# A change to a kernel

A Trainium2 kernel in raw Bass. Each change is traced through the code before it is run; then its result is given, and at the end why.

## The inputs

From the reference program:

~~~python
D_MODEL = 1024
BATCH = 1
SEQ = 512
DEPTH = 1
DEC_BATCH = 1
DEC_SEQ = 1024
PAST_LEN = 128
GRID_W = 64
HEAD_DIM = 64
N_Q_HEADS = 8
N_KV_HEADS = 2
Q_PER_KV = N_Q_HEADS // N_KV_HEADS
ATTN_WIDTH = N_Q_HEADS * HEAD_DIM
KV_WIDTH = N_KV_HEADS * HEAD_DIM
POOL_WINDOWS = (2, 4, 8, 16)
N_POOL_GROUPS = len(POOL_WINDOWS)
POOL_WIDTH = D_MODEL - ATTN_WIDTH
POOL_GROUP_DIM = POOL_WIDTH // N_POOL_GROUPS
MIX_WIDTH = ATTN_WIDTH + POOL_WIDTH
IN_WIDTH = ATTN_WIDTH + 2 * KV_WIDTH + POOL_WIDTH
D_FF = 4 * D_MODEL
Q_BLOCK = 128
ROPE_THETA = 10000.0
EPS = 1e-6
kernel_name = "hymba_attn_pool_encoder"
_drawn_inputs = setup_inputs
def setup_inputs(seed: int = 0) -> dict:
    key = jax.random.key(seed)
    ks = jax.random.split(key, 13)
    f32 = jnp.float32
    def nrm(k, shape, scale):
        return jax.random.normal(k, shape, f32) * scale
    return {
        "x_prompt": nrm(ks[0], (BATCH, SEQ, D_MODEL), 1.0),
        "x_sample": nrm(ks[1], (DEC_BATCH, DEC_SEQ, D_MODEL), 1.0),
        "norm1_g": 1.0 + nrm(ks[2], (DEPTH, D_MODEL), 0.05),
        "w_in": nrm(ks[3], (DEPTH, D_MODEL, IN_WIDTH), D_MODEL ** -0.5),
        "q_norm_g": 1.0 + nrm(ks[4], (DEPTH, HEAD_DIM), 0.05),
        "k_norm_g": 1.0 + nrm(ks[5], (DEPTH, HEAD_DIM), 0.05),
        "w_pool": nrm(ks[6], (DEPTH, N_POOL_GROUPS, POOL_GROUP_DIM, POOL_GROUP_DIM), POOL_GROUP_DIM ** -0.5),
        "pool_scale": 1.0 + nrm(ks[7], (DEPTH, POOL_WIDTH), 0.1),
        "w_out": nrm(ks[8], (DEPTH, MIX_WIDTH, D_MODEL), MIX_WIDTH ** -0.5),
        "norm2_g": 1.0 + nrm(ks[9], (DEPTH, D_MODEL), 0.05),
        "w_up": nrm(ks[10], (DEPTH, D_MODEL, D_FF), D_MODEL ** -0.5),
        "w_down": nrm(ks[11], (DEPTH, D_FF, D_MODEL), D_FF ** -0.5),
    }
def setup_inputs(seed=0):
    import zlib
    import numpy as np
    out = dict(_drawn_inputs(seed))
    spreads = {}
    factors = {'q_norm_g': 8.0, 'k_norm_g': 8.0}
    for name, (base, spread) in spreads.items():
        noise = np.random.default_rng([zlib.crc32(name.encode()), seed]).standard_normal(out[name].shape)
        drawn = base * np.exp(spread * noise) if base else spread * noise
        out[name] = __import__('jax').numpy.asarray(drawn.astype(out[name].dtype))
    for name, factor in factors.items():
        out[name] = (out[name] * factor).astype(out[name].dtype)
    return out
~~~

## The kernel

This version passes the check below. Parts that the changes do not touch are left out, as marked.

~~~python
from contextlib import ExitStack
import numpy as np
import concourse.bass as bass
from concourse import mybir
ALU = mybir.AluOpType
ACT = mybir.ActivationFunctionType
AX = mybir.AxisListType
F32 = mybir.dt.float32
F32R = mybir.dt.float32r
P = 128
D = 1024
KT = D // P
HEAD = 64
NQ, NKV = 8, 2
# ... lines 15 to 17 left out
QKVW = ATT + 2 * NKV * HEAD
GROUPS = 4
WINDOWS = (2, 4, 8, 16)
INW = QKVW + GROUPS * P
SEQ_P, SEQ_S = 512, 1024
T = SEQ_P + SEQ_S
TT = T // P
# ... lines 25 to 29 left out
PAD = 8
# ... lines 31 to 35 left out
SEQS = ((0, SEQ_P), (SEQ_P, SEQ_S))
UP0 = (0, SEQ_P + 2 * PAD)
UPW = T + 4 * PAD
def hybrid_layer(nc, x, g1, w_in, gqk, w_pool, pool_scale, w_out, g2, w_up, w_down,
                 ident_d, rope_d, edge_d, y):
    with ExitStack() as ctx:
        def sem(name):
            return ctx.enter_context(nc.semaphore(name))
        def at(name, off, shape, dt=F32):
            return nc.alloc_sbuf_tensor_at(name, [P] + shape, dt, offset=BASE + off)
        BASE = 640
        ident = at("ident", 0, [P])
        edge = at("edge", 512, [GROUPS, 2 * PAD])
        pscale = at("pscale", 768, [GROUPS])
        ssx = at("ssx", 800, [1])
        rsx = at("rsx", 832, [1])
# ... lines 52 to 60 stand in the diff
        epsqk = at("epsqk", 1280, [NQK])
        M = 1536
        X = M
        concat = at("concat", X, [KT, T])
        h2hi = at("h2hi", X, [KT, T], F32R)
        g1b = at("g1b", X, [D])
        gqkb = at("gqkb", X + 4096, [NQK, HEAD])
        rope = at("rope", X + 6656, [2, 2, HEAD])
        qn = at("qn", X + 8704, [NQK, HEAD])
# ... lines 70 to 73 left out
        R = X + 24576 + 4 * GROUPS * UPW
        QT = at("QT", R, [5, T])
        wraw = at("wraw", R, [KT, INW])
        V = at("V", R + 30720, [TT, NKV, 2 * HEAD], F32R)
        S = R + 43008
        wihi = at("wihi", S, [KT, INW], F32R)
        wilo = at("wilo", S + 40960, [KT, INW], F32R)
        hThi = at("hThi", S + 81920, [2, KT, 256], F32R)
        hTlo = at("hTlo", S + 81920 + 16384, [2, KT, 256], F32R)
        W = S + 114688
        xin = at("xin", W, [2, D])
        xs = at("xs", W + 8192, [D])
        qk = at("qk", W + 12288, [NQK, HEAD])
# ... lines 87 to 105 stand in the diff
        wolo = at("wolo", R2 + 32768, [KT, D], F32R)
        C = R2 + 65536
        chi = at("chi", C, [2, KT, P], F32R)
        clo = at("clo", C + 8192, [2, KT, P], F32R)
        xs2 = at("xs2", C + 16384, [D])
        g2b = at("g2b", C + 20480, [D])
        x2in = at("x2in", C + 49152, [2, D])
        yacc = at("yacc", R2, [TT, D])
        wdhi = at("wdhi", R2 + 49152, [FT, D], F32R)
# ... lines 115 to 123 left out
        ps = ctx.enter_context(nc.psum_tensor("ps", [P, 8, 512], F32))
        psw = ps[:].rearrange("p b c -> p (b c)")
# ... lines 126 to 160 left out
        win_step = sem("win_step")
# ... lines 162 to 165 left out
        k_dup = [sem("k_dup0"), sem("k_dup1")]
        vg_done = sem("vg_done")
        q_hi = sem("q_hi")
        q_lo = sem("q_lo")
        s_done = sem("s_done")
        max_done = sem("max_done")
        exp_done = sem("exp_done")
        inv_done = sem("inv_done")
        norm_done = sem("norm_done")
        pT_done = sem("pT_done")
# ... lines 176 to 182 stand in the diff
        wp_lo = sem("wp_lo")
        d_hi = sem("d_hi")
        d_lo = sem("d_lo")
# ... lines 186 to 215 left out
        hid_hi_done = sem("hid_hi_done")
        hid_lo_done = sem("hid_lo_done")
        down_done = sem("down_done")
# ... lines 219 to 253 stand in the diff
            pair, idx = pair + (idx + ahead) // s.per, (idx + ahead) % s.per
            if isinstance(pair, int) and pair >= NQ // 2:
                if s.n == 1:
                    return None
# ... lines 258 to 263 stand in the diff
            g, b = m // NB, m % NB
            s = min(b, 1)
            return g, b, pool_pos(s) + b * 512 - SEQS[s][0]
        def pool_pos(s):
            return UP0[s] + PAD
        @block.sync
        def _(sp):
            sp.dma_start(xin[:, 0], x[0:P]).then_inc(x_in[0], 16)
            sp.dma_start(g1b[:], g1.partition_broadcast(P)).then_inc(const_in, 16)
            sp.dma_start(ident[:], ident_d).then_inc(const_in, 16)
# ... lines 274 to 281 left out
            def load_x(t, i):
                sp.wait_ge(xs_done, t - 1)
                sp.dma_start(xin[:, i], x[bass.ds(t * P, P)]).then_inc(x_in[i], 16)
# ... lines 285 to 300 left out
            for seg, (c0, n) in enumerate(SEQS):
                for ready, kx in ((k_hi, KA), (k_lo, KB)):
                    sp.wait_ge(ready, seg + 1)
                    for kv in range(NKV):
                        a, b = kv * 64, (1 - kv) * 64
# ... lines 306 to 313 stand in the diff
            sp.wait_ge(wo_lo, KT)
            for i in range(2):
                sp.dma_start(x2in[:, i], x[i * P:(i + 1) * P]).then_inc(x2_in[i], 16)
            sp.dma_start(wuraw[:], w_up[0]).then_inc(wu_in, 16)
            with sp.Fori(0, TT // 2 - 1) as h:
                t = h * 2
                for i in range(2):
                    sp.wait_ge(x2_done, t + i + 1)
                    sp.dma_start(y[bass.ds((t + i) * P, P)], x2in[:, i]).then_inc(x2_stored[i], 16)
                for i in range(2):
                    sp.wait_ge(x2_stored[i], t * 8 + 16)
                    sp.wait_ge(xs2_done, t + i + 1)
                    sp.dma_start(x2in[:, i], x[bass.ds((t + i + 2) * P, P)]).then_inc(x2_in[i], 16)
# ... lines 327 to 351 left out
        def _(pe):
# ... lines 353 to 362 left out
            def project_qkv(t, i):
# ... lines 364 to 367 left out
                for out, c0, c1 in ((ps[:, 2, :], 0, 512), (ps[:, 3, 0:QKVW - 512], 512, QKVW)):
                    for k in range(KT):
                        if i == 0 and c0 == 0:
                            pe.wait_ge(wi_lo, k + 1)
                        mm = three(out, hThi[:, buf, k, tok:tok + P], hTlo[:, buf, k, tok:tok + P],
                                   wihi[:, k, c0:c1], wilo[:, k, c0:c1], k == 0, k == KT - 1)
                mm.then_inc(qkv_done, 1)
            def project_u(p, buf):
                pe.wait_ge(u_saved, p)
                for g in range(GROUPS):
                    c0 = QKVW + g * P
                    for k in range(KT):
                        mm = three(ps[:, 4 + g // 2, (g % 2) * 256:(g % 2) * 256 + 256],
                                   wihi[:, k, c0:c0 + P], wilo[:, k, c0:c0 + P],
                                   hThi[:, buf, k, :], hTlo[:, buf, k, :], k == 0, k == KT - 1)
                mm.then_inc(u_done, 1)
            def transpose_qk(t, i):
                pe.wait_ge(rope_done, t + 1)
                pe.wait_ge(qkT_saved, t)
                for j in range(5):
                    mm = pe.transpose(psw[:, 3072 + j * P:3072 + (j + 1) * P],
                                      roped[:, i % 2, 2 * j:2 * j + 2].rearrange("p h d -> p (h d)"), ident[:])
                mm.then_inc(qkT_done, 1)
# ... lines 391 to 401 left out
            transpose_x(0)
            transpose_x(1)
            with pe.Fori(0, NB - 1) as n:
# ... lines 405 to 462 stand in the diff
                pe.wait_ge(d_lo, m + 1)
                if m >= 4:
                    pe.wait_ge(*z_saver(m - 4))
                three(ps[:, m % 4], wphi[:, g], wplo[:, g], dhi[:, m % 2], dlo[:, m % 2],
                      True, True).then_inc(z_done, 1)
            def project_out(t, i):
                pe.wait_ge(c_lo, t + 1)
                if not isinstance(t, int) or t >= 2:
                    pe.wait_ge(x2_done, t - 1)
                for h in range(2):
                    for k in range(KT):
                        mm = three(ps[:, 2 * i + h], chi[:, i, k], clo[:, i, k],
                                   wohi[:, k, h * 512:(h + 1) * 512], wolo[:, k, h * 512:(h + 1) * 512],
                                   k == 0, k == KT - 1)
                mm.then_inc(out_done, 1)
            def transpose_x2(t):
                pe.wait_ge(xs2_done, t + 1)
                pe.wait_ge(h2_lo, t)
                for k in range(KT):
                    mm = pe.transpose(psw[:, 2048 + k * P:2048 + (k + 1) * P], xs2[:, k * P:(k + 1) * P], ident[:])
                mm.then_inc(xT2_done, 1)
# ... lines 484 to 493 left out
            def up_block(c, b):
# ... lines 495 to 497 left out
                for f in range(FT):
# ... lines 499 to 501 left out
                    for k in range(KT):
                        mm = three(ps[:, 6 + f], wuhi[:, k, f * P:(f + 1) * P], wulo[:, k, f * P:(f + 1) * P],
# ... lines 504 to 533 left out
        def _(act):
            def copy(out, in_, **kw):
                return act.activation(out, in_, ACT.Copy, **kw)
# ... lines 537 to 558 left out
            def project_block(n, last):
                for i in range(4):
# ... lines 561 to 574 left out
                    if i % 2:
                        p = n * 2 + i // 2
                        act.wait_ge(u_done, p + 1)
                        copy(up[:, :, bass.ds(p * 256 + PAD + 2 * PAD * ((n + 1) // 2), 256)],
                             psw[:, 2048:3072].rearrange("p (g c) -> p g c", g=GROUPS)).then_inc(u_saved, 1)
# ... lines 580 to 587 left out
            def split_k(seg):
                c0, n = SEQS[seg]
                for kv in range(NKV):
                    a = kv * 64
                    ins = copy(KA[a:a + 64, kv, c0:c0 + n], QT[a:a + 64, 4, c0:c0 + n])
                ins.then_inc(k_hi, 1)
# ... lines 594 to 649 stand in the diff
                g, b, c0 = unit_columns(m)
                if m >= 2:
# ... lines 652 to 658 stand in the diff
                if m + 1 < GROUPS * NB:
                    split_d(m + 1)
                if m < KT:
                    copy(wohi[:, m], woraw[:, m]).then_inc(wo_hi, 1)
                if m % 3 == 0:
                    g, b, _ = unit_columns(m)
                    act.wait_ge(z_done, m + 1)
                    copy(concat[:, 4 + g, b * 512:(b + 1) * 512], ps[:, m % 4], scale=pscale[:, g:g + 1]
                         ).then_inc(z_act, 1)
            def split_c(t, i):
                if not isinstance(t, int) or t >= 2:
                    act.wait_ge(out_done, t - 1)
                copy(chi[:, i], concat[:, :, bass.ds(t * P, P)]).then_inc(c_hi, 1)
            def square_x2(t, i):
# ... lines 673 to 675 left out
                act.activation(psw[:, 3072:4096], x2in[:, i], ACT.Square, accum_out=ssx[:]).then_inc(ss2_done, 1)
            def split_h2(t):
                act.wait_ge(xT2_done, t + 1)
                copy(h2hi[:, :, bass.ds(t * P, P)], psw[:, 2048:3072].rearrange("p (k c) -> p k c", k=KT)
                     ).then_inc(h2_hi, 1)
            def split_wu(c):
                act.wait_ge(wu_in, 16 * c + 16)
                act.wait_ge(up_done, FT * NB * c)
# ... lines 684 to 690 stand in the diff
            split_wu(0)
            with act.Fori(0, TT // 2 - 1) as h2:
# ... lines 693 to 700 left out
            def hidden(c, b):
                for f in range(FT):
# ... lines 703 to 706 left out
                    act.activation(relu[:], ps[:, 6 + f], ACT.Relu).then_inc(relu_done, 1)
                    act.wait_ge(relu_done, n + 1)
                    act.activation(hid_hi[:, b, f], relu[:], ACT.Square).then_inc(hid_hi_done, 1)
            def mlp_chunk(c, last):
# ... lines 711 to 713 left out
                copy(wdhi[:], wdraw[:]).then_inc(wd_hi, 1)
# ... lines 715 to 722 left out
        def _(dve):
            def minus(out, a, b):
                return dve.tensor_tensor(out, a, b.bitcast(F32), ALU.subtract)
# ... lines 726 to 750 left out
            def project_block(n, last):
                for i in range(4):
# ... lines 753 to 769 left out
                    dve.tensor_tensor(qn[:], qn[:], gqkb[:], ALU.mult).then_inc(qg_done, 1)
# ... lines 771 to 774 left out
                    dve.tensor_tensor(r, qn[:], rope[:, i % 2, 0].unsqueeze(1).to_broadcast([P, NQK, HEAD]),
                                      ALU.mult).then_inc(cos_done, 1)
                    dve.wait_ge(cos_done, t + 1)
                    dve.wait_ge(sin_done, t + 1)
                    dve.tensor_tensor(r, r, qsin[:], ALU.add).then_inc(rope_done, 1)
            with dve.Fori(0, NB - 1) as n:
                project_block(n, False)
            project_block(NB - 1, True)
            def split_k(seg):
                c0, n = SEQS[seg]
                dve.wait_ge(k_hi, seg + 1)
                for kv in range(NKV):
                    a = kv * 64
# ... lines 788 to 855 stand in the diff
                if m < KT:
                    dve.wait_ge(wo_hi, m + 1)
                    minus(wolo[:, m], woraw[:, m], wohi[:, m]).then_inc(wo_lo, 1)
                if m % 3:
                    g, b, _ = unit_columns(m)
                    dve.wait_ge(z_done, m + 1)
                    dve.tensor_scalar(concat[:, 4 + g, b * 512:(b + 1) * 512], ps[:, m % 4],
                                      pscale[:, g:g + 1], None, ALU.mult).then_inc(z_dve, 1)
            def split_c(t, i):
                dve.wait_ge(c_hi, t + 1)
                minus(clo[:, i], concat[:, :, bass.ds(t * P, P)], chi[:, i]).then_inc(c_lo, 1)
# ... lines 867 to 876 left out
            def split_h2(t):
                dve.wait_ge(h2_hi, t + 1)
                minus(h2lo[:, :, bass.ds(t * P, P)], psw[:, 2048:3072].rearrange("p (k c) -> p k c", k=KT),
                      h2hi[:, :, bass.ds(t * P, P)]).then_inc(h2_lo, 1)
# ... lines 881 to 930 left out
        def _(pool):
# ... lines 932 to 952 left out
            def project_block(n, last):
                for i in range(4):
# ... lines 955 to 966 left out
                    for to in range(2):
                        ins = pool.tensor_tensor(o4[:, :, :, to], q4[:, :, :, 1 - to],
# ... lines 969 to 974 left out
            steps = [(s, g, m) for s in range(2) for g in range(GROUPS) for m in range(g + 2)]
            def window_step(k):
                s, g, m = steps[k]
                n, w = SEQS[s][1], WINDOWS[g]
                if k:
                    pool.wait_ge(win_step, k)
                if m <= g:
                    size = n + 2 * PAD - (2 << m) + 1
                    src = up[:, g, UP0[s]:UP0[s] + n + 2 * PAD] if m == 0 else sw[:, (m + 1) % 2]
                    pool.tensor_tensor(sw[:, m % 2, 0:size], src[:, 0:size], src[:, 1 << m:(1 << m) + size],
                                       ALU.add).then_inc(win_step, 1)
                    return
                first = PAD - w // 2
                sums = sw[:, g % 2, first:first + n]
                for e, part in enumerate((sums[:, 0:PAD], sums[:, n - PAD:n])):
                    ins = pool.tensor_tensor(part, part, edge[:, g, e * PAD:(e + 1) * PAD], ALU.mult)
                ins.then_inc(win_edge, 1)
                pool.wait_ge(win_edge, s * GROUPS + g + 1)
                pool.tensor_scalar(sums, sums, 1.0 / w, 1.0, ALU.mult, ALU.mult).then_inc(win_done, 1)
                pool.wait_ge(win_done, s * GROUPS + g + 1)
                c0 = pool_pos(s)
# ... lines 996 to 1019 stand in the diff
                pool.tensor_tensor(dlo[:, m % 2], up[:, g, c0:c0 + 512], dhi[:, m % 2].bitcast(F32),
                                   ALU.subtract).then_inc(d_lo, 1)
# ... lines 1022 to 1026 left out
            pool.tensor_scalar(g2b[:], g2b[:], D ** 0.5, 1.0, ALU.mult, ALU.mult).then_inc(g2_scaled, 1)
# ... lines 1028 to 1034 left out
    for _, n in SEQS:
# ... lines 1036 to 1080 left out
~~~

## The check

Each version is built for the chip and then run in the instruction-level simulator with its race detector on. The run must end, and the outputs must be finite and agree with the reference within bounds. A version can fail by a data race, a semaphore race, a deadlock, NaN or inf, wrong values, a read of memory that it has not written, or a refusal by the build. The simulator fills memory that was never written with NaN and refuses most reads of bytes that still belong to an earlier tile.

## Change 1, to the kernel above

~~~diff
--- before.py
+++ after.py
@@ -52,9 +52,9 @@
         ssqk = at("ssqk", 864, [NQK])
         rsqk = at("rsqk", 928, [NQK])
         mexp = at("mexp", 992, [NQK])
-        nmax = at("nmax", 1056, [2, 4])
-        rsum = at("rsum", 1088, [2, 4])
-        rinv = at("rinv", 1120, [2, 4])
+        nmax = at("nmax", 1344, [2, 8])
+        rsum = at("rsum", 1408, [2, 8])
+        rinv = at("rinv", 1472, [2, 8])
         msx = at("msx", 1152, [1])
         msqk = at("msqk", 1184, [NQK])
         epsx = at("epsx", 1248, [1])
@@ -87,19 +87,20 @@
         qksq = at("qksq", W + 14848, [NQK, HEAD])
         KA = at("KA", S, [NKV, T], F32R)
         KB = at("KB", S + 12288, [NKV, T], F32R)
-        prob = at("prob", S + 24576, [2, 4, SEQ_S])
-        pThi = at("pThi", S + 57344, [2, 512], F32R)
-        pTlo = at("pTlo", S + 61440, [2, 512], F32R)
-        Qs = at("Qs", S + 65536, [2, 512], F32R)
-        Vg = at("Vg", S + 69632, [SEQ_S // P, 2 * HEAD], F32R)
-        half_o = at("half_o", S + 73728, [512])
-        sw = at("sw", S + 75776, [2, SEQ_S + 2 * PAD])
-        wp_raw = at("wp_raw", S + 84224, [GROUPS, P])
-        wphi = at("wphi", S + 86272, [GROUPS, P], F32R)
-        wplo = at("wplo", S + 88320, [GROUPS, P], F32R)
-        dhi = at("dhi", S + 90368, [2, 512], F32R)
-        dlo = at("dlo", S + 94464, [2, 512], F32R)
-        woraw = at("woraw", S + 98560, [KT, D])
+        prob = at("prob", S + 24576, [2, 4, 1024])
+        pThi = at("pThi", S + 57344, [4, 512], F32R)
+        pTlo = at("pTlo", S + 65536, [4, 512], F32R)
+        Qs = at("Qs", S + 73728, [4, 512], F32R)
+        Vg = at("Vg", S + 81920, [SEQ_S // P, 2 * HEAD], F32R)
+        o_full = at("o_full", S + 86016, [2, 512])
+        o_part = at("o_part", S + 90112, [512])
+        sw = at("sw", S + 92160, [2, SEQ_S + 2 * PAD])
+        woraw = at("woraw", S + 100480, [KT, D])
+        wp_raw = at("wp_raw", S, [GROUPS, P])
+        wphi = at("wphi", S + 2048, [GROUPS, P], F32R)
+        wplo = at("wplo", S + 4096, [GROUPS, P], F32R)
+        dhi = at("dhi", S + 79872, [2, 512], F32R)
+        dlo = at("dlo", S + 83968, [2, 512], F32R)
         h2lo = at("h2lo", R, [KT, T], F32R)
         R2 = R + 49152
         wohi = at("wohi", R2, [KT, D], F32R)
@@ -176,7 +177,8 @@
         pT_hi = sem("pT_hi")
         pT_lo = sem("pT_lo")
         pv_done = sem("pv_done")
-        o_half = sem("o_half")
+        o_copied = sem("o_copied")
+        o_moved = [sem("o_moved0"), sem("o_moved1")]
         o_saved = sem("o_saved")
         wp_in = sem("wp_in")
         wp_hi = sem("wp_hi")
@@ -219,35 +221,30 @@
         acc_done = sem("acc_done")
         y_out = sem("y_out")
         block = ctx.enter_context(nc.Block())
+        STEPS, GRP = 8, 4
         class Seq:
-            def __init__(self, n, jobs_before, tiles_before, groups_before):
+            def __init__(self, n):
                 self.n = n
                 self.start, self.len = SEQS[n]
-                self.nk = self.len // 512
-                self.nkt = self.len // P
-                self.jobs = [(qb, half) for qb in range(self.nk) for half in range(2)]
-                self.per = len(self.jobs)
-                self.j0 = jobs_before
-                self.t0 = tiles_before
-                self.group = 2 // self.nk
-                self.groups = 4 // self.group
-                self.g0 = groups_before
+                self.per = 1 if n == 0 else 4
+                self.tiles = 1024 // self.len
+                self.halves = 2 if n == 0 else 1
+                self.kts = self.len // P
             def job(self, pair, idx):
-                return self.j0 + pair * self.per + idx
-            def tile(self, pair, idx, kt):
-                return self.t0 + (pair * self.per + idx) * self.nkt + kt
-            def score_group(self, pair, idx, u):
-                return self.g0 + (pair * self.per + idx) * self.groups + u
-        seqs = [Seq(0, 0, 0, 0), Seq(1, 8, 8 * (SEQ_P // P), 16)]
-        JOBS = 8 + 16
-        def exp_groups(s, nxt, kt):
-            if not nxt or kt == 0:
-                return []
-            if kt < s.nkt - 1:
-                return [kt - 1] if kt - 1 < nxt[0].groups else []
-            return list(range(kt - 1, nxt[0].groups))
-        def tight(s, nxt, kt):
-            return nxt and kt == s.nkt - 1 and kt < nxt[0].groups
+                return NQ // 2 * self.n + pair * self.per + idx
+            def turn(self, pair, idx, k):
+                return self.job(pair, idx) * STEPS + k
+            def group(self, pair, idx, u):
+                return self.job(pair, idx) * GRP + u
+            def out(self, pair, idx, half):
+                return NQ * self.n + pair * self.per * self.halves + idx + half * (self.n == 0)
+            def parity(self, pair, idx):
+                return (idx if self.n else pair) % 2
+            def half_of(self, idx, k):
+                return idx % 2 if self.n else k // self.kts
+        seqs = [Seq(0), Seq(1)]
+        OUTS = NQ + 2 * NQ
+        GROUPS_ALL = seqs[1].group(NQ // 2, 0, 0)
         def pair_kv(pair):
             return pair // (NQ // 2 // NKV)
         def later_job(s, pair, idx, ahead):
@@ -258,6 +255,30 @@
                 over = (pair - NQ // 2) * s.per + idx
                 return seqs[1], over // seqs[1].per, over % seqs[1].per
             return s, pair, idx
+        def scored_in(s, pair, idx, k):
+            if k % 2:
+                return None
+            later = later_job(s, pair, idx, 1 if k < 4 else 2)
+            return later and (*later, (k // 2 + 2) % GRP)
+        def transposed_in(s, pair, idx, k):
+            if k + 2 < STEPS:
+                return s, pair, idx, k + 2
+            later = later_job(s, pair, idx, 1)
+            return later and (*later, k + 2 - STEPS)
+        def exped_in(s, pair, idx, k):
+            return scored_in(s, pair, idx, k - 1) if k % 2 else None
+        def inverted_in(s, pair, idx, k):
+            if k % 2:
+                return None
+            if k >= 2:
+                return scored_in(s, pair, idx, k - 2)
+            later = later_job(s, pair, idx, 1)
+            return later and (*later, 1)
+        def q_split_in(s, pair, idx, k):
+            later = later_job(s, pair, idx, 3)
+            if later and (k == 4 or (k == 6 and later[0].halves == 2)):
+                return (*later, (k - 4) // 2)
+            return None
         def z_saver(m):
             return (z_act, m // 3 + 1) if m % 3 == 0 else (z_dve, m - m // 3)
         def unit_columns(m):
@@ -306,8 +327,23 @@
                         sp.dma_start(kx[b:b + 64, kv, c0:c0 + n].bitcast(F32),
                                      kx[a:a + 64, kv, c0:c0 + n].bitcast(F32)
                                      ).then_inc(k_dup[seg], 16)
-            sp.dma_start(wp_raw[:], w_pool.rearrange("g c e -> c g e")).then_inc(wp_in, 16)
             sp.dma_start(woraw[:], w_out.rearrange("(k p) n -> p k n", p=P)).then_inc(wo_in, 16)
+            def move_out(s, pair, idx, half):
+                n = s.out(pair, idx, half)
+                a, b = half * 64, (1 - half) * 64
+                sp.wait_ge(o_copied, n + 1)
+                sp.dma_start(o_part[a:a + 64], o_full[b:b + 64, half]).then_inc(o_moved[half], 16)
+            for pair in range(NQ // 2):
+                for half in range(2):
+                    move_out(seqs[0], pair, 0, half)
+            with sp.Fori(0, NQ // 2 - 1) as pair:
+                for idx in range(4):
+                    move_out(seqs[1], pair, idx, idx % 2)
+            for idx in range(4):
+                if idx == 2:
+                    sp.wait_ge(s_done, seqs[1].group(NQ // 2, 0, 0))
+                    sp.dma_start(wp_raw[:], w_pool.rearrange("g c e -> c g e")).then_inc(wp_in, 16)
+                move_out(seqs[1], NQ // 2 - 1, idx, idx % 2)
             sp.wait_ge(z_done, GROUPS * NB)
             sp.dma_start(g2b[:], g2.partition_broadcast(P)).then_inc(g2_in, 16)
             sp.wait_ge(wo_hi, KT)
@@ -405,58 +441,68 @@
                 project_block(n, False)
             project_block(NB - 1, True)
             def scores(s, pair, idx, u):
-                j = s.job(pair, idx)
-                if u == 0:
-                    pe.wait_ge(q_lo, j + 1)
-                    pe.wait_ge(k_dup[s.n], 64)
-                if not isinstance(j, int) or j > 0 or u >= 2:
-                    pe.wait_ge(exp_done, 4 * j + (u - 1 if s.nk == 2 else 2 * u - 2))
+                g = s.group(pair, idx, u)
+                half = u // 2 if s.n == 0 else 0
+                if u % (GRP // s.halves) == 0:
+                    pe.wait_ge(q_lo, s.out(pair, idx, half) + 1)
+                pe.wait_ge(k_dup[s.n], 64)
+                if not isinstance(g, int) or g >= 2:
+                    pe.wait_ge(exp_done, g - 1)
                 kv = pair_kv(pair)
                 for h in range(2):
-                    qt = u * s.group + h // s.nk
-                    key0 = s.start + (h % s.nk) * 512
+                    qt = u if s.n else 2 * (u % 2) + h
+                    key0 = s.start + h * 512 * s.n
                     out = ps[:, 2 * (u % 2) + h]
-                    q = Qs[:, idx % 2, qt * P:(qt + 1) * P]
+                    q = Qs[:, 2 * s.parity(pair, idx) + half, qt * P:(qt + 1) * P]
                     pe.matmul(out, q, KA[:, bass.ds(kv, 1), key0:key0 + 512].rearrange("p a c -> p (a c)"),
                               start=True, stop=False)
                     mm = pe.matmul(out, q, KB[:, bass.ds(kv, 1), key0:key0 + 512].rearrange("p a c -> p (a c)"),
                                    start=False, stop=True)
                 mm.then_inc(s_done, 1)
-            def transpose_p(s, pair, idx, kt):
+            def transpose_p(s, pair, idx, k):
+                half = s.half_of(idx, k) if s.n == 0 else 0
+                if k % s.kts == 0:
+                    pe.wait_ge(norm_done, s.group(pair, idx, (half + 1) * GRP // s.halves))
+                if k < 2 and not (s.n == 0 and pair == 0):
+                    pe.wait_ge(pT_lo, s.turn(pair, idx, k) - 1)
+                for qt in range(4):
+                    u, c0 = (qt, 0) if s.n else (2 * half + qt // 2, (qt % 2) * 512)
+                    c0 += (k % s.kts) * P
+                    mm = pe.transpose(ps[:, 4 + k % 3, qt * P:(qt + 1) * P],
+                                      prob[:, s.parity(pair, idx), u, c0:c0 + P], ident[:])
+                mm.then_inc(pT_done, 1)
+            def values(s, pair, idx, k):
+                kt = k % s.kts
                 if kt == 0:
-                    pe.wait_ge(norm_done, 4 * s.job(pair, idx) + 4)
-                for qt in range(4):
-                    mm = pe.transpose(ps[:, 4 + kt % 2, qt * P:(qt + 1) * P],
-                                      prob[:, idx % 2, qt, kt * P:(kt + 1) * P], ident[:])
-                mm.then_inc(pT_done, 1)
-            def values(s, pair, idx, kt):
-                pe.wait_ge(pT_lo, s.tile(pair, idx, kt) + 1)
-                if kt == 0:
-                    pe.wait_ge(vg_done, NQ // 2 * s.n + pair + 1)
-                out = ps[:, 6 + idx % 2]
-                pe.matmul(out, Vg[:, kt], pThi[:, kt % 2], start=(kt == 0), stop=False)
-                pe.matmul(out, Vg[:, kt], pTlo[:, kt % 2], start=False, stop=(kt == s.nkt - 1)
+                    n = s.out(pair, idx, s.half_of(idx, k) if s.n == 0 else 0)
+                    if not isinstance(n, int) or n > 0:
+                        pe.wait_ge(o_copied, n)
+                if s.n and idx == 0 and k % 4 == 0:
+                    pe.wait_ge(vg_done, 2 * pair + 1 + k // 4)
+                pe.wait_ge(pT_lo, s.turn(pair, idx, k) + 1)
+                v = Vg[:, kt] if s.n else V[:, kt, pair_kv(pair)]
+                pe.matmul(ps[:, 7], v, pThi[:, k % 4], start=(kt == 0), stop=False)
+                pe.matmul(ps[:, 7], v, pTlo[:, k % 4], start=False, stop=(kt == s.kts - 1)
                           ).then_inc(pv_done, 1)
-            def attend_pair(s, pair):
+            def attend(s, pair):
                 for idx in range(s.per):
-                    nxt = later_job(s, pair, idx, 1)
-                    for kt in range(s.nkt):
-                        if kt + 1 < s.nkt:
-                            transpose_p(s, pair, idx, kt + 1)
-                        elif nxt and not tight(s, nxt, kt):
-                            transpose_p(*nxt, 0)
-                        if nxt and kt < nxt[0].groups:
-                            scores(*nxt, kt)
-                        values(s, pair, idx, kt)
-                        if tight(s, nxt, kt):
-                            transpose_p(*nxt, 0)
-            for u in range(seqs[0].groups):
+                    for k in range(STEPS):
+                        if transposed_in(s, pair, idx, k):
+                            transpose_p(*transposed_in(s, pair, idx, k))
+                        if scored_in(s, pair, idx, k):
+                            scores(*scored_in(s, pair, idx, k))
+                        values(s, pair, idx, k)
+            for u in range(GRP):
                 scores(seqs[0], 0, 0, u)
+            scores(seqs[0], 1, 0, 0)
             transpose_p(seqs[0], 0, 0, 0)
-            for s in seqs:
-                with pe.Fori(0, NQ // 2 - 1) as pair:
-                    attend_pair(s, pair)
-                attend_pair(s, NQ // 2 - 1)
+            scores(seqs[0], 1, 0, 1)
+            transpose_p(seqs[0], 0, 0, 1)
+            for pair in range(NQ // 2):
+                attend(seqs[0], pair)
+            with pe.Fori(0, NQ // 2 - 1) as pair:
+                attend(seqs[1], pair)
+            attend(seqs[1], NQ // 2 - 1)
             pe.wait_ge(wp_lo, 1)
             for m in range(GROUPS * NB):
                 g = m // NB
@@ -594,56 +640,62 @@
             act.wait_ge(qkT_saved, TT)
             act.wait_ge(u_done, TT // 2)
             split_k(0)
-            def split_q(s, pair, idx):
+            def split_q(s, pair, idx, unit):
                 j = s.job(pair, idx)
-                qb, half = s.jobs[idx]
-                a = half * 64
-                c0 = s.start + qb * 512
-                if isinstance(j, int) and j == seqs[1].j0:
-                    act.wait_ge(s_done, seqs[0].score_group(0, j - 1, 0))
-                elif not isinstance(j, int) or j >= 2:
-                    act.wait_ge(s_done, s.score_group(pair, idx - 1, 0))
-                copy(Qs[a:a + 64, idx % 2], QT[a:a + 64, bass.ds(pair, 1), c0:c0 + 512]
+                half = s.half_of(idx, unit * s.kts)
+                a, c0 = half * 64, s.start + idx // 2 * 512
+                if not isinstance(j, int) or j >= 2:
+                    act.wait_ge(s_done, GRP * (j - 1))
+                copy(Qs[a:a + 64, 2 * s.parity(pair, idx) + unit], QT[a:a + 64, bass.ds(pair, 1), c0:c0 + 512]
                      .rearrange("p a c -> p (a c)")).then_inc(q_hi, 1)
             def exps(s, pair, idx, u):
-                act.wait_ge(max_done, s.score_group(pair, idx, u) + 1)
-                for qt in range(u * s.group, (u + 1) * s.group):
-                    c0 = (u % 2) * 1024 + (qt % s.group) * 512
-                    act.activation(prob[:, idx % 2, qt, 0:s.len], psw[:, c0:c0 + s.len],
-                                   ACT.Exp, bias=nmax[:, idx % 2, qt:qt + 1],
-                                   accum_out=rsum[:, idx % 2, qt:qt + 1]).then_inc(exp_done, 1)
-            def split_p(s, pair, idx, kt):
-                act.wait_ge(pT_done, s.tile(pair, idx, kt) + 1)
-                copy(pThi[:, kt % 2], ps[:, 4 + kt % 2]).then_inc(pT_hi, 1)
-            def attend_pair(s, pair):
+                act.wait_ge(max_done, s.group(pair, idx, u) + 1)
+                b = s.parity(pair, idx)
+                for h in range(s.tiles):
+                    c0, q = h * s.len, u * s.tiles + h
+                    ins = act.activation(prob[:, b, u, c0:c0 + s.len],
+                                         psw[:, (u % 2) * 1024 + c0:(u % 2) * 1024 + c0 + s.len],
+                                         ACT.Exp, bias=nmax[:, b, q:q + 1], accum_out=rsum[:, b, q:q + 1])
+                ins.then_inc(exp_done, 1)
+            def split_p(s, pair, idx, k):
+                act.wait_ge(pT_done, s.turn(pair, idx, k) + 1)
+                copy(pThi[:, k % 4], ps[:, 4 + k % 3]).then_inc(pT_hi, 1)
+            def copy_out(s, pair, idx, half):
+                n = s.out(pair, idx, half * (s.n == 0))
+                last = s.kts * (half + 1) if s.n == 0 else STEPS
+                act.wait_ge(pv_done, s.turn(pair, idx, last))
+                if not isinstance(n, int) or n >= 2:
+                    act.wait_ge(o_saved, n - 1)
+                copy(o_full[:, half], ps[:, 7]).then_inc(o_copied, 1)
+            def attend(s, pair):
                 for idx in range(s.per):
-                    j = s.job(pair, idx)
-                    nxt = later_job(s, pair, idx, 1)
-                    for kt in range(s.nkt):
-                        if kt + 1 < s.nkt:
-                            split_p(s, pair, idx, kt + 1)
-                        elif nxt and not tight(s, nxt, kt):
-                            split_p(*nxt, 0)
-                        for u in exp_groups(s, nxt, kt):
-                            exps(*nxt, u)
-                        if tight(s, nxt, kt):
-                            split_p(*nxt, 0)
-                        if kt == s.nkt - 2 and later_job(s, pair, idx, 2):
-                            split_q(*later_job(s, pair, idx, 2))
-                    a, b = (0, 64) if s.jobs[idx][1] == 0 else (64, 0)
-                    act.wait_ge(pv_done, s.tile(pair, idx, s.nkt - 1) + 1)
-                    act.wait_ge(o_saved, j)
-                    copy(half_o[a:a + 64], ps[b:b + 64, 6 + idx % 2]).then_inc(o_half, 1)
-            split_q(seqs[0], 0, 0)
-            split_q(seqs[0], 0, 1)
-            for u in range(seqs[0].groups):
+                    for k in range(STEPS):
+                        if transposed_in(s, pair, idx, k):
+                            split_p(*transposed_in(s, pair, idx, k))
+                        if exped_in(s, pair, idx, k):
+                            exps(*exped_in(s, pair, idx, k))
+                        if q_split_in(s, pair, idx, k):
+                            split_q(*q_split_in(s, pair, idx, k))
+                        if k % s.kts == s.kts - 1:
+                            copy_out(s, pair, idx, s.half_of(idx, k))
+            for unit in range(2):
+                split_q(seqs[0], 0, 0, unit)
+            for u in range(GRP):
                 exps(seqs[0], 0, 0, u)
+                if u < 2:
+                    split_q(seqs[0], 1, 0, u)
+            split_q(seqs[0], 2, 0, 0)
+            exps(seqs[0], 1, 0, 0)
+            split_p(seqs[0], 0, 0, 0)
+            split_q(seqs[0], 2, 0, 1)
+            split_p(seqs[0], 0, 0, 1)
+            exps(seqs[0], 1, 0, 1)
             split_k(1)
-            split_p(seqs[0], 0, 0, 0)
-            for s in seqs:
-                with act.Fori(0, NQ // 2 - 1) as pair:
-                    attend_pair(s, pair)
-                attend_pair(s, NQ // 2 - 1)
+            for pair in range(NQ // 2):
+                attend(seqs[0], pair)
+            with act.Fori(0, NQ // 2 - 1) as pair:
+                attend(seqs[1], pair)
+            attend(seqs[1], NQ // 2 - 1)
             act.wait_ge(wp_in, 16)
             copy(wphi[:], wp_raw[:]).then_inc(wp_hi, 1)
             def split_d(m):
@@ -652,7 +704,7 @@
                     act.wait_ge(z_done, m - 1)
                 copy(dhi[:, m % 2], up[:, g, c0:c0 + 512]).then_inc(d_hi, 1)
             act.wait_ge(win_step, WINDOW_STEPS)
-            act.wait_ge(pv_done, seqs[1].tile(NQ // 2, 0, 0))
+            act.wait_ge(o_saved, OUTS)
             act.wait_ge(wo_in, 16)
             split_d(0)
             for m in range(GROUPS * NB):
@@ -684,7 +736,6 @@
                 copy(wuhi[:], wuraw[:]).then_inc(wu_hi, 1)
             act.wait_ge(z_dve, GROUPS * NB - GROUPS)
             act.wait_ge(z_act, GROUPS)
-            act.wait_ge(o_saved, JOBS)
             split_c(0, 0)
             split_c(1, 1)
             square_x2(0, 0)
@@ -788,68 +839,68 @@
                     ins = minus(KB[a:a + 64, kv, c0:c0 + n], QT[a:a + 64, 4, c0:c0 + n], KA[a:a + 64, kv, c0:c0 + n])
                 ins.then_inc(k_lo, 1)
             split_k(0)
-            def split_q(s, pair, idx):
-                qb, half = s.jobs[idx]
-                a, b = half * 64, (1 - half) * 64
-                c0 = s.start + qb * 512
-                dve.wait_ge(q_hi, s.job(pair, idx) + 1)
-                minus(Qs[b:b + 64, idx % 2], QT[a:a + 64, bass.ds(pair, 1), c0:c0 + 512]
-                      .rearrange("p a c -> p (a c)"), Qs[a:a + 64, idx % 2]).then_inc(q_lo, 1)
+            def split_q(s, pair, idx, unit):
+                half = s.half_of(idx, unit * s.kts)
+                a, b, c0 = half * 64, (1 - half) * 64, s.start + idx // 2 * 512
+                slot = 2 * s.parity(pair, idx) + unit
+                dve.wait_ge(q_hi, s.out(pair, idx, unit) + 1)
+                minus(Qs[b:b + 64, slot], QT[a:a + 64, bass.ds(pair, 1), c0:c0 + 512]
+                      .rearrange("p a c -> p (a c)"), Qs[a:a + 64, slot]).then_inc(q_lo, 1)
             def maxes(s, pair, idx, u):
-                dve.wait_ge(s_done, s.score_group(pair, idx, u) + 1)
-                dve.tensor_reduce(nmax[:, idx % 2, u * s.group:(u + 1) * s.group],
+                dve.wait_ge(s_done, s.group(pair, idx, u) + 1)
+                dve.tensor_reduce(nmax[:, s.parity(pair, idx), u * s.tiles:(u + 1) * s.tiles],
                                   psw[:, (u % 2) * 1024:(u % 2) * 1024 + 1024].rearrange("p (q c) -> p q c", c=s.len),
                                   AX.X, ALU.max, negate=True).then_inc(max_done, 1)
             def inverses(s, pair, idx, u):
-                q0, q1 = u * s.group, (u + 1) * s.group
-                dve.wait_ge(exp_done, 4 * s.job(pair, idx) + q1)
-                dve.reciprocal(rinv[:, idx % 2, q0:q1], rsum[:, idx % 2, q0:q1]).then_inc(inv_done, 1)
-            def group_values(s, pair):
-                if not isinstance(pair, int) or pair or s.n:
-                    dve.wait_ge(pv_done, s.tile(pair, 0, 0))
-                t0 = s.start // P
-                dve.tensor_copy(Vg[:, 0:s.nkt], V[:, t0:t0 + s.nkt, bass.ds(pair_kv(pair), 1), :]
+                b, q0, q1 = s.parity(pair, idx), u * s.tiles, (u + 1) * s.tiles
+                dve.wait_ge(exp_done, s.group(pair, idx, u) + 1)
+                dve.reciprocal(rinv[:, b, q0:q1], rsum[:, b, q0:q1]).then_inc(inv_done, 1)
+            def group_values(pair, part):
+                k0, k1 = part * 4, part * 4 + 4
+                t0 = SEQS[1][0] // P
+                dve.tensor_copy(Vg[:, k0:k1], V[:, t0 + k0:t0 + k1, bass.ds(pair_kv(pair), 1), :]
                                 .rearrange("p t a d -> p t (a d)").bitcast(F32)).then_inc(vg_done, 1)
-            def split_p(s, pair, idx, kt):
-                dve.wait_ge(pT_hi, s.tile(pair, idx, kt) + 1)
-                minus(pTlo[:, kt % 2], ps[:, 4 + kt % 2], pThi[:, kt % 2]).then_inc(pT_lo, 1)
-            def attend_pair(s, pair):
+            def split_p(s, pair, idx, k):
+                dve.wait_ge(pT_hi, s.turn(pair, idx, k) + 1)
+                minus(pTlo[:, k % 4], ps[:, 4 + k % 3], pThi[:, k % 4]).then_inc(pT_lo, 1)
+            def attend(s, pair, last=False):
                 for idx in range(s.per):
-                    nxt = later_job(s, pair, idx, 1)
-                    for kt in range(s.nkt):
-                        if kt + 1 < s.nkt:
-                            split_p(s, pair, idx, kt + 1)
-                        elif nxt and not tight(s, nxt, kt):
-                            split_p(*nxt, 0)
-                        if nxt and kt < nxt[0].groups:
-                            maxes(*nxt, kt)
-                        for u in exp_groups(s, nxt, kt):
-                            inverses(*nxt, u)
-                        if tight(s, nxt, kt):
-                            split_p(*nxt, 0)
-                        if kt == s.nkt - 2 and later_job(s, pair, idx, 2):
-                            split_q(*later_job(s, pair, idx, 2))
-                    qb, half = s.jobs[idx]
-                    a = half * 64
-                    c0 = s.start + qb * 512
-                    dve.wait_ge(o_half, s.job(pair, idx) + 1)
-                    dve.tensor_tensor(concat[a:a + 64, bass.ds(pair, 1), c0:c0 + 512].rearrange("p a c -> p (a c)"),
-                                      ps[a:a + 64, 6 + idx % 2], half_o[a:a + 64], ALU.add).then_inc(o_saved, 1)
-                nxt = later_job(s, pair, s.per - 1, 1)
-                if nxt:
-                    group_values(nxt[0], nxt[1])
-            group_values(seqs[0], 0)
-            split_q(seqs[0], 0, 0)
-            split_q(seqs[0], 0, 1)
-            for u in range(seqs[0].groups):
+                    for k in range(STEPS):
+                        if inverted_in(s, pair, idx, k):
+                            inverses(*inverted_in(s, pair, idx, k))
+                        if s.n and idx == 0 and k == 1:
+                            dve.wait_ge(pv_done, s.turn(pair, 0, 0))
+                            group_values(pair, 1)
+                        if s.n and idx == 3 and k == 6 and not last:
+                            dve.wait_ge(pv_done, s.turn(pair, 3, 4))
+                            group_values(pair + 1, 0)
+                        if transposed_in(s, pair, idx, k):
+                            split_p(*transposed_in(s, pair, idx, k))
+                        if scored_in(s, pair, idx, k):
+                            maxes(*scored_in(s, pair, idx, k))
+                        if k % 2 and q_split_in(s, pair, idx, k - 1):
+                            split_q(*q_split_in(s, pair, idx, k - 1))
+            for unit in range(2):
+                split_q(seqs[0], 0, 0, unit)
+            maxes(seqs[0], 0, 0, 0)
+            for u in range(1, GRP):
                 maxes(seqs[0], 0, 0, u)
-                inverses(seqs[0], 0, 0, u)
+                split_q(*((seqs[0], 1, 0, u - 1) if u < 3 else (seqs[0], 2, 0, 0)))
+                inverses(seqs[0], 0, 0, u - 1)
+            inverses(seqs[0], 0, 0, GRP - 1)
+            maxes(seqs[0], 1, 0, 0)
+            split_p(seqs[0], 0, 0, 0)
+            inverses(seqs[0], 1, 0, 0)
+            split_q(seqs[0], 2, 0, 1)
+            maxes(seqs[0], 1, 0, 1)
+            split_p(seqs[0], 0, 0, 1)
             split_k(1)
-            split_p(seqs[0], 0, 0, 0)
-            for s in seqs:
-                with dve.Fori(0, NQ // 2 - 1) as pair:
-                    attend_pair(s, pair)
-                attend_pair(s, NQ // 2 - 1)
+            group_values(0, 0)
+            for pair in range(NQ // 2):
+                attend(seqs[0], pair)
+            with dve.Fori(0, NQ // 2 - 1) as pair:
+                attend(seqs[1], pair)
+            attend(seqs[1], NQ // 2 - 1, True)
             dve.wait_ge(wp_hi, 1)
             minus(wplo[:], wp_raw[:], wphi[:]).then_inc(wp_lo, 1)
             for m in range(GROUPS * NB):
@@ -996,24 +1047,53 @@
                 pool.tensor_tensor(up[:, g, c0:c0 + n], sums, up[:, g, c0:c0 + n], ALU.subtract
                                    ).then_inc(win_step, 1)
             assert len(steps) == WINDOW_STEPS
-            half = len(steps) // 2
             pool.wait_ge(u_saved, TT // 2)
             pool.wait_ge(u_done, TT // 2)
-            step, invs = 0, 0
+            done = 0
+            def normalize(s, pair, idx, u):
+                b = s.parity(pair, idx)
+                pool.wait_ge(inv_done, s.group(pair, idx, u) + 1)
+                for h in range(s.tiles):
+                    p = prob[:, b, u, h * s.len:(h + 1) * s.len]
+                    q = u * s.tiles + h
+                    ins = pool.tensor_scalar(p, p, rinv[:, b, q:q + 1], 1.0, ALU.mult, ALU.mult)
+                ins.then_inc(norm_done, 1)
+            def add_out(n, normalized):
+                half = n % 2
+                pair, c0 = (n // 2, 0) if n < NQ else ((n - NQ) // 4, SEQS[1][0] + (n - NQ) % 4 // 2 * 512)
+                a = half * 64
+                pool.wait_ge(norm_done, normalized)
+                if done:
+                    pool.wait_ge(win_step, done)
+                pool.wait_ge(o_copied, n + 1)
+                pool.wait_ge(o_moved[half], 16 * (n // 2 + 1))
+                pool.tensor_tensor(concat[a:a + 64, pair, c0:c0 + 512], o_full[a:a + 64, half],
+                                   o_part[a:a + 64], ALU.add).then_inc(o_saved, 1)
+                pool.wait_ge(o_saved, n + 1)
+            for u in range(GRP):
+                normalize(seqs[0], 0, 0, u)
+            normalize(seqs[0], 1, 0, 0)
             for s in seqs:
                 for pair in range(NQ // 2):
                     for idx in range(s.per):
-                        for qt in range(4):
-                            if qt % s.group == 0:
-                                invs += 1
-                            pool.wait_ge(inv_done, invs)
-                            p = prob[:, idx % 2, qt, 0:s.len]
-                            pool.tensor_scalar(p, p, rinv[:, idx % 2, qt:qt + 1], 1.0, ALU.mult, ALU.mult
-                                               ).then_inc(norm_done, 1)
-                        for _ in range(2 if step < half else 1):
-                            if step < len(steps):
-                                window_step(step)
-                                step += 1
+                        nxt, nxt2 = later_job(s, pair, idx, 1), later_job(s, pair, idx, 2)
+                        n = s.out(pair, idx, 0)
+                        if nxt:
+                            normalize(*nxt, 1)
+                            normalize(*nxt, 2)
+                        if n:
+                            add_out(n - 1, min(s.group(pair, idx, 0) + GRP + 3, GROUPS_ALL))
+                        if nxt:
+                            normalize(*nxt, 3)
+                        for _ in range(1 if s.n == 0 else 2):
+                            if done < len(steps):
+                                window_step(done)
+                                done += 1
+                        if nxt2:
+                            normalize(*nxt2, 0)
+                        if s.n == 0:
+                            add_out(n, s.group(pair, idx, 0) + 2 * GRP + 1)
+            add_out(OUTS - 1, GROUPS_ALL)
             for m in range(GROUPS * NB):
                 g, b, c0 = unit_columns(m)
                 pool.wait_ge(d_hi, m + 1)
~~~

### Trace

1. Hunks in order.
 - nmax/rsum/rinv move to 1344, 1408, 1472 as [2,8].
 - SBUF: prob [2,4,1024], pThi/pTlo/Qs four slots, Vg, new o_full, o_part, sw, woraw; wp_raw/wphi/wplo at S, dhi/dlo at S+79872 and S+83968.
 - Semaphores: o_half becomes o_copied and o_moved[2].
 - Seq counters and schedule helpers are rewritten.
 - sp: o_part DMAs; w_pool load moved behind s_done.
 - pe: scores, transpose_p (banks 4-6), values (bank 7).
 - act: split_q, exps, split_p, copy_out. Then `o_saved >= OUTS` before split_d.
 - dve: the same stages and group_values.
 - pool: normalize and add_out.

2. Space. epsqk at 1280 holds NQK floats; NQK = 10 gives 40 bytes, ending 1320. nmax 1344..1408, rsum 1408..1472, rinv 1472..1536 = M. In S: pThi 57344+8192=65536, pTlo to 73728, Qs to 81920, Vg 8*128*4=4096 to 86016, o_full to 90112, o_part to 92160, sw 2*1040*4=8320 to 100480, woraw 32768 to 133248. Before, woraw ended at 131328, so growth is 1920 bytes. R2 = R+49152 = S+6144, because S = R+43008. So wohi lies over S+6144..38912, wolo over S+38912..71680, and C = S+71680: chi to S+79872, clo S+79872..88064, xs2 S+88064..92160, g2b S+92160..96256, x2in S+120832..129024. wp_raw/wphi/wplo at S..S+6144 sit just below wohi and over KA. dhi/dlo, S+79872..88064, coincide with clo.

3. Are woraw, at S+100480, and its DMA free of hThi (S+81920..98304), hTlo (S+98304..114688) and xin at W = S+114688? The woraw DMA stands after the k_dup loop, and sp waits `k_lo >= 2`. Segment-1 split_k on act follows `act.wait_ge(u_done, TT // 2)` and `qkT_saved >= TT`, so projections are over. x2in load waits wo_lo >= KT. g2b (S+92160, over sw) loads after z_done = 12. This closes.

4. Counters. GRP=4, STEPS=8. Seq0 jobs 0..3, Seq1 jobs 4+4*pair+idx, to 19. turn(s1,0,0)=32. out: s0 = 2*pair+half, s1 = 8+4*pair+idx; 24 = OUTS. For s1, `q_hi, s.out(pair, idx, unit)+1` has unit 0. GROUPS_ALL = (4+16)*4 = 80. later_job from s0 pair 3 ahead 1 gives over = (4-4)*1+0 = 0, hence s1 (0,0); ahead 3 from pair 1 gives pair 4, s1 (0,0).

5. Score order. Prologue: groups 0..3, then 4 and 5. scored_in: k=0 → next job u=2, k=2 → u=3, k=4 → job+2 u=0, k=6 → u=1. So groups run 6,7,8,9: consecutive. `exp_done >= g-1` means exp of g-2, same bank pair u%2. exps go at k=1,3,5,7 for the preceding k. In scores the s0 half for u is u//2, and q slot 2*parity+half; u=2 waits q_lo for out+half+1. maxes on dve at k. Consistent.

6. Q slots. split_q for job+3 at k=4 (unit 0), k=6 (unit 1 for s0) waits `s_done >= GRP*(j-1)`: jobs up to j-2 all scored, freeing parity j%2. At job i, j=i+3: needs groups to 4(i+2), i.e. job i+1 u=3, issued by pe at k=2. Good. Does parity alternate across the seam? s0 pair 3 gives 1, s1 idx 0 gives 0. Yes. Prologue: jobs 0,1,2 split; job 2 unit 0 after exps of groups 0..3, waiting s_done>=4. Order of q_hi: job0 u0,u1, job1 u0,u1, job2 u0,u1. dve order: (1,0),(1,1),(2,0), then (2,1). Good. For s1, Qs a-half is `half`, b the other; KA dup holds both. s1 slot 2*parity only.

7. Prologue deadlock? act: exps 0, split(1,0), exps 1, split(1,1), exps 2, exps 3, split_q(2,0), exps(1,u0)=group 4, split_p turn 0, split_q(2,1), split_p turn 1, group 5. pe: groups 0..4, transpose 0, group 5, transpose 1. Group 4 requires q_lo >= 3 and exp_done >= 3. dve: max0, max1, q(1,0), inv0, max2, q(1,1), inv1, max3, q(2,0) needing q_hi 5, which needs s_done 4: available. inv2, inv3, max4, split_p 0 (pT_hi 1), inv 4, q(2,1), max5, split_p 1. pT_done turn 0 needs norm_done >= group(0,0,2)=2; pool has normalised after inv. No cycle.

8. Steady job i. pe at k: transpose turn+2, score, values. transpose k+2 uses bank 4+(k%3), where k is within the job: turns 0..7 use 4,5,6,4,5,6,4,5, next job 0 uses 4, 1 uses 5. Bank 4 was last read by turn 6, bank 5 by turn 7. `k<2` waits `pT_lo >= turn-1`: for turn 8, pT_lo >= 7 covers turn 6. For turn 9, 8 covers turn 7. For k>=3 the prior user is turn-3: at transpose of turn t, pe has already run values(t-3), which waited pT_lo >= t-2. For k=2 bank 6, prior use is k=5, older. Closed. pThi slot k%4: act writes turn t after pT_done t+1; the values of t-4 must be finished. Transpose t is queued after values(t-3) on pe, and matmuls start and complete in program order per the Trainium skill on TensorE, so pT_done implies it. dve follows through pT_hi.

9. Values in bank 7. `o_copied >= n` before each start. copy_out on act waits pv_done at the end, writes o_full[half], waits o_saved >= n-1. half for s1 is idx%2, n%2 agrees. At the end step of s1 job i, act's copy_out is after split_p and exps of that step; next job values(0) waits for it. pe at k=7 has already issued transpose 9. o_saved >= n-1 requires add_out(n-2): pool's.

10. Pool order at job i s1: normalize(nxt,1), (nxt,2), add_out(n-1), (nxt,3), windows, (nxt2,0). add_out's n-1 copied at the end of job i-1. copy_out for n needs o_saved >= n-1, i.e. add_out(n-2), done in job i-1. For s0, pair p: add_out(2p-1), then at the end add_out(2p), whose out half 0 copies after step 3. normalize(nxt2,0) comes before it: score at k=4, exps at k=5, inverse at k=6. copy_out of half 1 at k=7 needs o_saved >= 2p, i.e. add_out(2p-1), done. Turns at k=6 transpose next job turn 0, needing norm_done of group next u0,u1: normalize(nxt,1) early. In s1, norm_done >= all four of next job at k=6: u=3 is scored k=2, exp k=3, inverted k=4; normalized after add_out(n-1). Fine.

11. add_out waits `norm_done >= normalized`. n>0 in job i: group(i,0)+7, from nxt 1,2: groups 4(i+1)+3 = 4i+7 issued. Final job: min(...)=80. s0 end: 4i+9, after nxt2's u0. Matches. `win_step >= done`: for m>g steps does win_step increment? Yes, on the subtract. The s1 out index mapping: pair=(n-8)//4, half n%2. Correct. o_part: move_out on sp overwrites o_part[half] after o_copied n+1, and that copy waited o_saved n-1, so the earlier reader is done. Sp order of halves is n order.

12. Does a wait on o_moved see competing increments? Each semaphore has one DMA outstanding, serialised through o_saved. The first o_full write, at S+86016, overlies hThi; projections ended. The Vg write, at S+81920, likewise follows u_done through q_hi.

13. prob reuse: exps of job j+2 u=0 at k=5 of job j (s1) writes prob[parity j, u0, all 1024 columns], while transposes of job j for k=6,7 were issued by pe at k=4 and k=5. exps at k=5 follows score at k=4; s_done for it follows transpose k=6 but the transpose for k=7 is issued at pe k=5. In act, split_p(transposed_in(k=5)) = turn 7 comes before the exps in that same step and waits `pT_done`. So turn 7 is finished. In s0, the same. Closed. rsum/nmax: nmax for j+2 written by maxes at k=4; its previous readers are exps of job j, complete. rinv u0 written at k=6; normalize of job j finished.

14. Vg. group_values(pair,1) at k=1 of idx 0 writes kt 4..7 after pv_done of the previous pair: turn(pair,0,0). group_values(pair+1,0) at idx 3, k=6 after turn(3,4). vg_done: prologue 1, pair p part 1 → 2p+2, next part 0 → 2p+3; wait 2p+1+k//4. pe's k=4 needs it, dve k=1 does. At dve k=1, pv_done needs turn 8 prior values, whose pT_lo came earlier. At k=6, pv_done of step 3: earlier. No cycle.

15. wp_raw at S over KA is loaded after s_done all: KA covers S..12288, including KV 0, and KB is untouched. wphi written by act after wp_in. Is the sp placement, idx==2 of the last job set, satisfiable? Last scores finish during job idx 2. move_out(idx 1) precedes; values do not depend on wp. Fine. wohi at S+6144 overlaps KA/KB/prob/pThi: written in the act loop after `o_saved >= OUTS`, which implies all. wolo covers prob, pThi and pTlo, to S+71680. dhi/dlo over Qs's tail and Vg/o_full: act's split_d follows o_saved; dlo on pool follows d_hi. wplo, S+4096, after wp_hi.

16. clo over dhi/dlo: split_c on dve after c_hi; z_dve and z_act waits in act imply the z matmuls are done. chi S+71680..79872 lies over pTlo/Qs, done. Pool's wait on the removed `o_saved >= JOBS` is replaced by the earlier OUTS. The concat reading order is thus covered. concat shares X with qn and rope: written by pool after everything projects; act's last qkT_saved precedes. The sw region, windows 40 steps: 4 + 2*16 = 36 slots? steps = 2*(2+3+4+5)=28, so all fit.

17. Race-detector subtleties: sp's first move_out DMA writes o_part over hTlo/hThi bytes after o_copied; act's order covers pe's reads through u_done. dve writing Vg while V in s0 is used directly: `V` is F32R and written in projection; s0 values no longer wait vg_done, but pT_lo from dve follows. V's writer is in the left-out lines; if on dve or act, pT_lo and q_hi chains cover it. The partition offset in add_out uses the same a for all inputs, and copy_out copies all 128 partitions from PSUM on act, legal.

18. Same-engine hazards: nmax is read by act after max_done; pool normalize reads rinv by inv_done. add_out reads o_full and o_part, waits both. pool's inv_done order: dve issues inverses at k=0 (nxt u1), k=2 (u2), k=4 (u3), k=6 (nxt2 u0): consecutive. inverted_in k=2 → scored_in k=0 = u2. Good.

19. Forecast: every followed access has a wait. The riskiest is exps of the job after next overwriting prob, closed by `split_p` waiting `pT_done` in the same step. Left-out lines on V's writer and the Fori handling of waits remain as residual risk. A pass is expected.

Verdict before the run: it passes the check (chance of passing: 77 in 100).

### Result

The version passed the check.

## Why change 1 passed

A near version failed with a data race:

~~~text
RaceCondition: Serialization hazard (Pool instruction with Q7 core 4 reading SBUF partitions 64-79 then Pool instruction with Q7 core 0 reading SBUF partitions 64-79): the earlier instruction is Pool instruction #108 and engine Pool is only synchronized with Pool instructions through #96 when the current instruction issues; two Q7 cores both reading, or both writing, the same 16 SBUF partitions at the same time can corrupt data and hang the Pool engine (seen on trn2 hardware). Make the Pool engine wait for the earlier instruction's completion before it issues the current one.
Earlier instruction:
[cut]
~~~

From that version to this one:

~~~diff
--- before.py
+++ after.py
@@ -245,4 +245,5 @@
         seqs = [Seq(0), Seq(1)]
         OUTS = NQ + 2 * NQ
+        GROUPS_ALL = seqs[1].group(NQ // 2, 0, 0)
         def pair_kv(pair):
             return pair // (NQ // 2 // NKV)
@@ -1058,12 +1059,16 @@
                     ins = pool.tensor_scalar(p, p, rinv[:, b, q:q + 1], 1.0, ALU.mult, ALU.mult)
                 ins.then_inc(norm_done, 1)
-            def add_out(n):
+            def add_out(n, normalized):
                 half = n % 2
                 pair, c0 = (n // 2, 0) if n < NQ else ((n - NQ) // 4, SEQS[1][0] + (n - NQ) % 4 // 2 * 512)
                 a = half * 64
+                pool.wait_ge(norm_done, normalized)
+                if done:
+                    pool.wait_ge(win_step, done)
                 pool.wait_ge(o_copied, n + 1)
                 pool.wait_ge(o_moved[half], 16 * (n // 2 + 1))
                 pool.tensor_tensor(concat[a:a + 64, pair, c0:c0 + 512], o_full[a:a + 64, half],
                                    o_part[a:a + 64], ALU.add).then_inc(o_saved, 1)
+                pool.wait_ge(o_saved, n + 1)
             for u in range(GRP):
                 normalize(seqs[0], 0, 0, u)
@@ -1078,5 +1083,5 @@
                             normalize(*nxt, 2)
                         if n:
-                            add_out(n - 1)
+                            add_out(n - 1, min(s.group(pair, idx, 0) + GRP + 3, GROUPS_ALL))
                         if nxt:
                             normalize(*nxt, 3)
@@ -1088,6 +1093,6 @@
                             normalize(*nxt2, 0)
                         if s.n == 0:
-                            add_out(n)
-            add_out(OUTS - 1)
+                            add_out(n, s.group(pair, idx, 0) + 2 * GRP + 1)
+            add_out(OUTS - 1, GROUPS_ALL)
             for m in range(GROUPS * NB):
                 g, b, c0 = unit_columns(m)
~~~

The riskiest place is Pool's add of half outputs, moved there from the vector engine. Per the message, two Q7 cores must not read, or both write, the same 16 SBUF partitions at once; in a compute instruction cores count from the operand's start partition. `normalize` and the window steps start at partition 0, so core 4 serves 64-79. `add_out` with `half` 1 reads `o_full[a:a + 64, half]` from 64, so core 0 serves 64-79. The GPSIMD page says consecutive Pool instructions are no barrier between cores.

Three waits separate them: `pool.wait_ge(norm_done, normalized)` and `pool.wait_ge(win_step, done)` before the add, `pool.wait_ge(o_saved, n + 1)` after it. `normalized` equals the groups already issued: 4i+7 in job i mid-way, 4i+9 at the end of a first-sequence job, 80 at the last.

The near version lacked all three. Its message pairs core 4 of #108 with a later core 0 on 64-79, Pool synchronized only through #96: likely a normalization followed by an odd `add_out`; the pair is not named. That covers the waits before the add; the failure without only the trailing wait is not run. In the old kernel the add ran as `dve.tensor_tensor(concat[a:a + 64`, so Pool's attention loop held only full-width work.

On a chip. No chip run of this version is shown, and a pass in the simulator leaves that open.

The trace in hindsight. The forecast was right, but the real risk was not identified. Step 11 came nearest: it recounted `norm_done` and `win_step` correctly, yet not as the guard between Q7 cores, and no step treats the trailing `o_saved` wait. Step 17 took the start at `a` as a matter of legality only; step 18 lists "Same-engine hazards" but checks cross-engine waits.

False: step 16, "windows 40 steps": the count is 28, and 36 places are offered, as it then says. Step 17, "writes o_part over hTlo/hThi bytes": `o_part` is S+90112 to S+92160, inside `hThi` alone; `hTlo` starts at S+98304. Step 15, "wohi at S+6144 overlaps KA/KB/prob/pThi": `wohi` ends at S+38912, inside `prob`, and `pThi` starts at S+57344, so only `wolo` reaches it. Step 16, "Pool's wait on the removed `o_saved >= JOBS`": the removed wait was the scalar engine's, `act.wait_ge(o_saved, JOBS)`, and so is the `OUTS` wait that replaces it.

Step 17 rested on left-out lines for the writer of `V`. The pass settles, for the simulator, that doubt and the `prob` reuse of step 13.

To carry over. When a Pool instruction on partitions 64-127 is placed among full-width Pool instructions, check for a completion wait on each side of it, because its cores are counted from its start partition.
